# A change to a kernel

A Trainium2 kernel in raw Bass. Each change is traced through the code before it is run; then its result is given, and at the end why.

## The inputs

From the reference program:

~~~python
D_MODEL = 1024
BATCH = 1
SEQ = 1024
DEPTH = 1
CHUNK = 64
POOL_WIDTH = 1024
POOL_WINDOWS = (2, 4, 8, 16)
POOL_GROUPS = len(POOL_WINDOWS)
POOL_GROUP_WIDTH = POOL_WIDTH // POOL_GROUPS
HGRN_WIDTH = 1024
HGRN_EXPAND = 128
HGRN_HEADS = HGRN_WIDTH // HGRN_EXPAND
HGRN_HEAD_V = HGRN_WIDTH // HGRN_HEADS
MIX_WIDTH = POOL_WIDTH + HGRN_WIDTH
IN_WIDTH = 2 * POOL_WIDTH + 4 * HGRN_WIDTH
EPS = 1e-6
MIX_WIDTH_2 = D_MODEL
HEAD_DIM = 64
ATTN_WIDTH = MIX_WIDTH_2 // 2
ATTN_HEADS = ATTN_WIDTH // HEAD_DIM
SGU_WIDTH = MIX_WIDTH_2 - ATTN_WIDTH
SGU_GROUP_DIM = 64
SGU_GROUPS = SGU_WIDTH // SGU_GROUP_DIM
SGU_CHUNK = 128
DILATED_PATTERNS = ((128, 1), (512, 4), (2048, 16))
BLOCK_Q = 128
ROPE_THETA = 500000.0
ROT_DIM = HEAD_DIM // 4
ROT_HALF = ROT_DIM // 2
D_FF = ((8 * D_MODEL // 3 + 255) // 256) * 256
IN_PROJ_WIDTH = 3 * ATTN_WIDTH + 2 * SGU_WIDTH
RMS_EPS = 1e-6
LN_EPS = 1e-5
_drawn_inputs = setup_inputs
def setup_inputs(seed=0):
    out = dict(first_inputs(seed))
    for name, value in second_inputs(seed + 1).items():
        if name != "x":
            out[name + "_2"] = value
    return out
def setup_inputs(seed=0):
    import zlib
    import numpy as np
    out = dict(_drawn_inputs(seed))
    spreads = {}
    factors = {'ada_b': 3.178,
     'pool_scale': 12.975,
     'hgrn_norm_w': 10.055,
     'sgu_ln_gain_2': 6.401,
     'sgu_ln_bias_2': 35.819}
    for name, (base, spread) in spreads.items():
        noise = np.random.default_rng([zlib.crc32(name.encode()), seed]).standard_normal(out[name].shape)
        drawn = base * np.exp(spread * noise) if base else spread * noise
        out[name] = __import__('jax').numpy.asarray(drawn.astype(out[name].dtype))
    for name, factor in factors.items():
        out[name] = (out[name] * factor).astype(out[name].dtype)
    return out
~~~

## The kernel

This version passes the check below. Parts that the changes do not touch are left out, as marked.

~~~python
import math
from contextlib import ExitStack
import numpy as np
import concourse.bass as bass
import concourse.mybir as mybir
F32 = mybir.dt.float32
F32R = mybir.dt.float32r
I32 = mybir.dt.int32
ACT = mybir.ActivationFunctionType
ALU = mybir.AluOpType
AX = mybir.AxisListType
P = 128
D = 1024
S = 1024
KT = D // P
NT = S // P
HALF = 512
PAGE = 1024
HEADS = 8
SPANS = [64, 32, 16, 8, 4]
BASE = 4
NL = len(SPANS)
POOL_WINDOWS = (2, 4, 8, 16)
GROUPS = 4
# ... lines 25 to 34 left out
EPS = 1e-6
# ... lines 36 to 42 left out
VEC = [("ada_b", 24), ("norm_pre_w", 8), ("pool_scale", 8), ("hgrn_lower_bounds", 8),
# ... lines 44 to 46 left out
for _name, _n in VEC:
    VROW[_name] = VROWS
    VROWS += _n
# ... lines 50 to 56 stand in the diff
PRODUCTS = ["A11", "S2", "S1", "S3", "A22", "A12", "S4"]
FIRST_PRODUCTS = ["A11", "A12", "S2", "S1", "S3", "A22", "S4"]
NPR = len(PRODUCTS)
OUT = {name: a + 1 for a, name in enumerate(("U2", "U3", "C22", "U4", "C21", "C11", "C12"))}
READ_BY = {"S2": "U2", "S1": "U4", "S3": "U3", "A22": "C21", "A12": "C11", "S4": "C12"}
W_SLOT = {"A11": 0, "S2": 1, "S1": 2, "A12": 3, "S3": 4, "A22": 5, "S4": 6}
X_OF = {"A11": "B11", "S2": "T2", "S1": "T1", "S3": "T3", "A22": "T4", "A12": "B21", "S4": "B22"}
BANK_OF = {name: b for b, name in enumerate(FIRST_PRODUCTS)}
DOWN = ["P1", "P2", "P6", "P7", "P5", "P4", "P3"]
DJ = FT // 2
# ... lines 67 to 75 left out
for _n in range(D_P7, D_P6 + DJ):
    for _name, _n0 in (("P7", D_P7), ("P6", D_P6)):
        if 0 <= _n - _n0 < DJ:
# ... lines 79 to 84 stand in the diff
    return [(n, DOWN[n // DJ], n % DJ) for n in range(DN)]
TASKS = 11
SPAN_TASK = [4, 5, 7, 8, 9]
# ... lines 88 to 91 left out
B_IQ, B_IK, B_IV, B_IU, B_IVS = [IN2_BLOCKS.index(_b) for _b in range(5)]
# ... lines 93 to 100 stand in the diff
MIX2_ORDER = [4, 5, 6, 7, 0, 1, 2, 3]
def program(nc, ap):
    ctx = ExitStack()
    with ctx:
        def sb(name, shape, dt=F32):
            return ctx.enter_context(nc.sbuf_tensor(name, shape, dt))
        def sem(name):
            return ctx.enter_context(nc.semaphore(name))
        h_hi = sb("h_hi", [P, KT, S], F32R)
        h_hi_at = nc.sbuf_base - KT * S * 4
# ... lines 111 to 116 stand in the diff
        arena_at = nc.sbuf_base - 27 * PAGE * 4
# ... lines 118 to 122 left out
        psum = ctx.enter_context(nc.psum_tensor("psum", [P, 8, HALF], F32))
        def rounded_pages(name, i, n):
            return nc.alloc_sbuf_tensor_at(name, [P, n * PAGE], F32R, offset=arena_at + i * PAGE * 4)
# ... lines 126 to 129 left out
        def page(i, n=1):
            return arena[:, i * PAGE:(i + n) * PAGE]
        def tiles(i, n=NT):
            return page(i, n).rearrange("p (t c) -> p t c", c=PAGE)
# ... lines 134 to 137 left out
        def col(name, i=0, n=1):
            return cols[:, VROW[name] + i:VROW[name] + i + n]
# ... lines 140 to 146 left out
        ss = st[:, 56:72]
# ... lines 148 to 155 left out
        ms_half0 = st[:, 136:144]
        ms_pair = [st[:, 144 + 4 * i:148 + 4 * i] for i in range(2)]
        rstd_pair = [st[:, 152 + 4 * i:156 + 4 * i] for i in range(2)]
# ... lines 159 to 173 left out
        PW = [23, 19]
# ... lines 175 to 183 stand in the diff
        ROPE_T = [page(23)[:, 0:512], page(23)[:, 512:1024], page(26)[:, 0:512]]
# ... lines 185 to 198 left out
        b_tile = {"B21": [b21[:, j, :] for j in range(DJ)], "B12": [b12[:, j, :] for j in range(DJ)], "B22": b22,
                  "B11": [w_raw[:, j // 2, (j % 2) * HALF:(j % 2 + 1) * HALF] for j in range(8)]
                  + [b21[:, 11, :], b12[:, 11, :], page(2)[:, HALF:]]}
        a_ring = [halves(19, 1)[:, 0, :], halves(19, 1)[:, 1, :], halves(23, 1)[:, 0, :], halves(23, 1)[:, 1, :]]
        XB, XA = tiles(10, 4), tiles(4, 4)
# ... lines 204 to 223 left out
        x_mid = [nc.dram_tensor(f"x_mid{i}", [NT, P, D], F32, kind="Internal").ap() for i in range(2)]
        act_op = nc.dram_tensor("act_op", [NPR, DJ, P, HALF], F32, kind="Internal").ap()
        raw_in = [sem(f"raw_in{i}") for i in range(RAW)]
        w_rounded, w_ready, w_used = sem("w_rounded"), sem("w_ready"), sem("w_used")
        c_in, const_in, vec_in, pos_in, row_in = sem("c_in"), sem("const_in"), sem("vec_in"), sem("pos_in"), sem("row_in")
        x_in = [sem(f"x_in{t}") for t in range(NT)]
        ada_in = [sem(f"ada_in{i}") for i in range(4)]
        gate_in, gate_acc = sem("gate_in"), sem("gate_acc")
# ... lines 232 to 234 left out
        ss_done, ms_done, sqrt_done, rstd_done = sem("ss_done"), sem("ms_done"), sem("sqrt_done"), sem("rstd_done")
        xn_done, tr_full, hi_done, lo_tmp, lo_done = (sem("xn_done"), sem("tr_full"), sem("hi_done"),
                                                      sem("lo_tmp"), sem("lo_done"))
        whole_done = sem("whole_done")
        sig_done, gsig_done, g_done, vt_done, q_done = (sem("sig_done"), sem("gsig_done"), sem("g_done"),
                                                        sem("vt_done"), sem("q_done"))
# ... lines 241 to 247 left out
        v_done, kd_done, pick_done, s_done = sem("v_done"), sem("kd_done"), sem("pick_done"), sem("s_done")
        sq_done, ln_done, rs_done, o1_done, o_done = (sem("sq_done"), sem("ln_done"), sem("rs_done"),
                                                      sem("o1_done"), sem("o_done"))
        pu_done, pgs_done, pg_done, win_step, pd_done, pm_full, pmix_done, pw_in, rc_in = (
            sem("pu_done"), sem("pgs_done"), sem("pg_done"), sem("win_step"), sem("pd_done"), sem("pm_full"),
            sem("pmix_done"), sem("pw_in"), sem("rc_in"))
        sp_hi, sp_lo, yb_full, ycp_done, ysq_done = (sem("sp_hi"), sem("sp_lo"), sem("yb_full"),
                                                     sem("ycp_done"), sem("ysq_done"))
        sum_done, res_done, spilled = sem("sum_done"), sem("res_done"), [sem("spilled0"), sem("spilled1")]
# ... lines 257 to 274 left out
        b_in = [(s_, 32) for s_ in ada_in] + [(bias_in, 16), (freq_in, 16)]
        b22_taken, t_sum, t_rounded = sem("b22_taken"), sem("t_sum"), sem("t_rounded")
# ... lines 277 to 287 stand in the diff
            ada_v = ap["ada_w"][0].rearrange("(k p) n -> k p n", p=P)
            def load_ada(k):
                sp.dma_start(page(ADA + 2 * (k % 4), 2), ada_v[k][:, 0:2 * D]).then_inc(ada_in[k % 4], 16)
            sp.dma_start(c_col, ap["c"].rearrange("a (k p) -> p (a k)", p=P), allow_slow_non_contiguous=True).then_inc(c_in, 16)
# ... lines 292 to 309 left out
            def slot_tm(s):
                return w_raw[:, s, :].rearrange("p (k c) -> p k c", c=HALF)
            def load(s, dst, src):
                sp.dma_start(dst, src).then_inc(raw_in[s], 16)
# ... lines 314 to 321 left out
            with sp.Fori(1, HEADS) as h:
                for s, c in enumerate((C_F, C_GH, C_V, C_Q)):
                    sp.wait_ge(w_ready, 4 * h + s - 3)
                    load(s, slot_fm(s), w_in_fm[h + c])
            for i, g in enumerate(G_ORDER):
# ... lines 327 to 339 stand in the diff
                    load(s, slot_tm(s), w_in2_tm[blk][s])
            for n in range(2):
                for s in range(4):
                    sp.wait_ge(w_ready, U_OUT2 + 4 * n + s - 3)
# ... lines 344 to 410 left out
                sp.dma_start(b_tile["B11"][j], down_b[0][0][:, j, :]).then_inc(b_in[0][0], 16)
# ... lines 412 to 417 left out
            for n in range(6, DN):
# ... lines 419 to 425 left out
                if n in (59, 70):
                    x, t0 = (XB, 0) if n == 59 else (XA, 4)
# ... lines 428 to 436 left out
        def _(pool):
            unit_scale = ones[:].rearrange("p (a n) -> p a n", a=1).to_broadcast([P, KT, P])
            def split(u, s, landed, after):
                c = s % 2
                raw = w_raw[:, s, :]
                pool.wait_ge(raw_in[s], landed)
                if after is not None:
                    pool.wait_ge(*after)
                pool.tensor_tensor(w_hi[:, c, :].rearrange("p (a n) -> p a n", n=P), raw.rearrange("p (a n) -> p a n", n=P),
                                   unit_scale, ALU.mult).then_inc(w_rounded, 1)
                pool.wait_ge(w_rounded, u + 1)
                pool.tensor_tensor(w_lo[:, c, :], raw, w_hi[:, c, :].bitcast(F32), ALU.subtract).then_inc(w_ready, 1)
# ... lines 449 to 458 stand in the diff
            A11, A12, A21, A22 = [a_raw(name, 0) for name in ("A11", "A12", "A21", "A22")]
            TT(s_raw["S1"], A21, A22, ALU.add).then_inc(s0_done, 1)
            TT(s_raw["S3"], A21, A11, ALU.subtract).then_inc(s0_done, 1)
# ... lines 462 to 470 left out
            for q, name in enumerate(FIRST_PRODUCTS):
                if q == 4:
                    pool.wait_ge(tr_full, T_BASE[4] + KT)
                hi, lo = w_slot(name)
# ... lines 475 to 496 left out
        def _(pe):
# ... lines 498 to 512 left out
            def tm_rows(c, kk, k, t, start, stop):
                xh = h_hi[:, k, t * P:(t + 1) * P]
                xl = h_lo[:, k, t * P:(t + 1) * P]
                wh = w_hi[:, c, kk * HALF:(kk + 1) * HALF]
                wl = w_lo[:, c, kk * HALF:(kk + 1) * HALF]
                pe.matmul(psum[:, t, :], xh, wh, start=start, stop=False)
                pe.matmul(psum[:, t, :], xh, wl, start=False, stop=False)
                return pe.matmul(psum[:, t, :], xl, wh, start=False, stop=stop)
# ... lines 521 to 534 left out
            def transpose_half(n, half, ks, src=None):
                for k in ks:
                    i = T_BASE[n] + KT * (1 - half) + k
                    if i - T_BASE[n] >= 4:
                        taken(i - 3)
                    for a in range(4):
                        t = 4 * half + a
                        mm = pe.transpose(psum[:, half_bank(n, half) + k % 4, a * P:(a + 1) * P], (Y if src is None else src)[:, t, k * P:(k + 1) * P], ident[:])
                    mm.then_inc(tr_full, 1)
# ... lines 544 to 709 left out
            head(HEADS - 1, pool_half)
            for g in range(1, GROUPS):
                for j in range(4):
                    pool_unit(g, j)
# ... lines 714 to 732 stand in the diff
                    if last:
                        mm.then_inc(w_used, 1)
# ... lines 735 to 779 stand in the diff
            pe.wait_ge(xn_done, 2 * NT)
            transpose_half(1, 0, range(4))
            ready(U_IN2 + 1)
# ... lines 783 to 867 left out
            tm_block(U_OUT2, range(4), yb_full, None)
# ... lines 869 to 875 stand in the diff
                pe.matmul(o, wh[:, at], xh, start=(k == 0), stop=False)
                pe.matmul(o, wh[:, at], xl, start=False, stop=False)
                return pe.matmul(o, wl[:, at], xh, start=False, stop=(k == 3))
# ... lines 879 to 958 left out
        def _(act):
            A = act.activation
            def copy(out, in_):
                return A(out, in_, ACT.Copy)
# ... lines 963 to 977 left out
            def take_hi_half(n, half, mul):
                for k in range(KT):
                    act.wait_ge(tr_full, T_BASE[n] + KT * (1 - half) + k + 1)
                    A(h_hi[:, k, half * HALF:(half + 1) * HALF], psum[:, half_bank(n, half) + k % 4, :], ACT.Identity,
                      scale=mul(k)).then_inc(hi_done, 1)
# ... lines 983 to 1113 left out
                pool_in(1, j)
# ... lines 1115 to 1129 stand in the diff
                    act.wait_ge(ysq_done, 16 * e + 8 * n + i)
                A((page(24)[:, 0:HALF], JUNK3)[e], psum[:, t, :], ACT.Square,
                  accum_out=ss[:, 8 * n + t:8 * n + t + 1]).then_inc(ysq_done, 1)
            def half0_squares(e, u_last):
                for t in range(NT):
                    y_square(e, 0, t, t, u_last)
# ... lines 1136 to 1144 left out
            def take_b22(mul):
                take_p1(0, 0)
                act.wait_ge(spilled_a, 16 * 4)
                for k in range(4):
                    act.wait_ge(tr_full, T_BASE[4] + KT + 2 * k + 2)
                    src = psum[:, 4 + (2 * k + 1) % 4, :]
                    A(r22[:, k, :], src, ACT.Identity, scale=mul(k + 4)).then_inc(b22_taken, 1)
                    A(x_hi["B22"][:, k, :], src, ACT.Identity, scale=mul(k + 4)).then_inc(b22_taken, 1)
                    for a, (name, raw) in enumerate((("T1", r11), ("T2", t2_raw), ("T3", r22))):
                        act.wait_ge(t_sum, 4 * k + a + 1)
                        copy(x_hi[name][:, k, :], raw[:, k, :]).then_inc(t_rounded, 1)
                act.wait_ge(spilled[1], 16 * 4)
                for k in range(4):
                    act.wait_ge(t_sum, 4 * k + 4)
                    copy(x_hi["T4"][:, k, :], r21[:, k, :]).then_inc(t_rounded, 1)
            def residual_pairs(e, u_last, done, n, mul):
                for r in range(5):
                    if r < 4:
                        for a, t in enumerate(PAIRS[r]):
                            y_square(e, 1, 2 * r + a, t, u_last)
# ... lines 1165 to 1173 stand in the diff
                        act.wait_ge(rstd_done, M_RES[e] + r + 1)
                        A(Y[:, t, :], XR[:, t, :], ACT.Identity, scale=rstd_pair[r % 2][:, 3:4]).then_inc(xn_done, 1)
                    if r < 4:
                        for a, t in enumerate(PAIRS[r]):
                            act.wait_ge(res_done, NT * e + 2 * r + a + 1)
# ... lines 1179 to 1197 stand in the diff
            act.dma_start(LN_ROWS[:, 512:1024], ap["sgu_ln_bias_2"][0].partition_broadcast(P)).then_inc(lnrow_in, 16)
# ... lines 1199 to 1337 left out
        def _(dve):
# ... lines 1339 to 1357 left out
            def take_lo_half(n, half, mul):
                for k in range(KT):
                    dve.wait_ge(hi_done, T_BASE[n] + KT * (1 - half) + k + 1)
                    at = h_hi[:, k, half * HALF:(half + 1) * HALF].bitcast(F32)
                    STT(h_lo[:, k, half * HALF:(half + 1) * HALF], psum[:, half_bank(n, half) + k % 4, :], mul(k), at,
                        ALU.mult, ALU.subtract).then_inc(lo_done, 1)
# ... lines 1364 to 1580 left out
            def pool_out(g):
                for dt in range(2):
                    dve.wait_ge(pm_full, 2 * g + dt + 1)
                    dve.wait_ge(pg_done, 2 * g + dt + 1)
                    m = mixp[2 * G_ORDER[g] + dt]
                    STT(m, two_banks(2 + dt), col("pool_scale", 2 * G_ORDER[g] + dt), m, ALU.mult, ALU.mult).then_inc(pmix_done, 1)
# ... lines 1587 to 1593 left out
            for g in range(1, GROUPS):
                for c in range(2):
                    window(g, c)
# ... lines 1597 to 1609 stand in the diff
                    TT(y(t), psum[:, t, :], row[:, 0:HALF], ALU.mult).then_inc(ycp_done, 1)
                TS(ms_half0, ss[:, 0:NT], 1.0 / D, EPS, ALU.mult, ALU.add).then_inc(sum_done, 1)
            def take_b11(mul):
# ... lines 1613 to 1617 left out
            def take_b22(mul):
# ... lines 1619 to 1634 left out
            def residual_pairs(e, done, y, row, n=None, mul=None):
                for r in range(5 if n is not None else 4):
                    m, rs = ms_pair[r % 2], rstd_pair[r % 2]
                    if r < 4:
# ... lines 1639 to 1645 stand in the diff
                        dve.wait_ge(ss_done, done + 2 * r)
                        t0 = PAIRS[r - 1][0]
                        x = TS(m[:, 2:4], ss[:, t0:t0 + 2], 1.0 / D, EPS, ALU.mult, ALU.add)
                    x.then_inc(ms_done, 1)
                    dve.wait_ge(sqrt_done, M_RES[e] + r + 1)
# ... lines 1651 to 1659 stand in the diff
                        TS(Y[:, t, :], XR[:, t, :], rs[:, 2:3], None, ALU.mult).then_inc(xn_done, 1)
                    if r < 4:
                        for a, t in enumerate(PAIRS[r]):
                            dve.wait_ge(x_in[t], 16 * (e + 2))
                            dve.wait_ge(ycp_done, 16 * e + NT + 2 * r + a + 1)
                            w0 = 0
                            for yy in y(t):
                                w = yy.shape[-1]
# ... lines 1668 to 1682 stand in the diff
            tril = page(25)[:, 0:P].rearrange("p (a j) -> p a j", a=1).to_broadcast([P, SGU_G, P])
# ... lines 1684 to 1712 left out
            def vs_norm():
# ... lines 1714 to 1723 left out
                TT(vs_b, vs_b, row3[0], ALU.mult).then_inc(lnorm, 1)
# ... lines 1725 to 1730 stand in the diff
                    else:
                        dve.wait_ge(w_used, U_IN2 + 4 * b + 4)
                    if scale is None:
                        dve.tensor_copy(dst[:, t, :], psum[:, t, :]).then_inc(in2_free, 1)
# ... lines 1735 to 1891 left out
                B11, B12, B21, B22 = [b_tile[x][j] for x in ("B11", "B12", "B21", "B22")]
# ... lines 1893 to 1908 left out
            def out_sum(p, t):
                bank = psum[:, 4 * (p % 2) + t, :]
# ... lines 1911 to 1927 left out
                else:
                    dve.wait_ge(sums_out, OUT0 + D_OUT["C22"] + 2 * t + 2)
                    TT(c12[:, t, :], bank, c12[:, t, :], ALU.add).then_inc(sums_out, 1)
            def by_row(y, t, half, i):
                dve.wait_ge(ysq_done, 32 + i + 1)
# ... lines 1933 to 1939 stand in the diff
                dve.reciprocal(rstd[:, t:t + 1], ms[:, t:t + 1]).then_inc(rstd_done, 1)
                dve.wait_ge(rstd_done, M_RES[2] + i + 1)
                dve.wait_ge(x_in[t], 16 * 4)
                dve.wait_ge(ycp_done, n_cp)
# ... lines 1944 to 2025 left out
~~~

## The check

Each version is built for the chip and then run in the instruction-level simulator with its race detector on. The run must end, and the outputs must be finite and agree with the reference within bounds. A version can fail by a data race, a semaphore race, a deadlock, NaN or inf, wrong values, a read of memory that it has not written, or a refusal by the build. The simulator fills memory that was never written with NaN and refuses most reads of bytes that still belong to an earlier tile.

## Change 1, to the kernel above

~~~diff
--- before.py
+++ after.py
@@ -50,7 +50,7 @@
 U_HGRN = 0
 U_POOL = U_HGRN + 4 * HEADS
 U_OUT = U_POOL + 4 * GROUPS
-U_IN2 = U_OUT + 16
+U_IN2 = U_OUT
 U_OUT2 = U_IN2 + 20
 U_DOWN = U_OUT2 + 8
 RAW = 4
@@ -79,6 +79,22 @@
             D_SUM[_name, _n - _n0] = len(D_SUM) + 1
 for _j in range(DJ):
     D_SUM["P5", _j], D_SUM["P4", _j] = 2 * DJ + _j + 1, 3 * DJ + _j + 1
+O_PRODUCTS = ["P1", "P7", "P6", "P5", "P4", "P3", "P2"]
+OJ = 8
+ON = NPR * OJ
+O_TAIL = 2
+O_BASE = 8
+O_LANDED = {"B11": 0, "B12": 2, "B22": 4, "B21": 6}
+O_TILE = {"P1": "B11", "P7": "B12", "P6": "B11", "P5": "B12", "P4": "B11", "P3": "B22", "P2": "B21"}
+O_POOL = {"S3": 0, "S1": OJ, "S2": 2 * OJ, "T4": 3 * OJ, "S4": 4 * OJ}
+O_DVE = {"T3": 0, "T2": OJ, "T1": 2 * OJ}
+O_T3, O_T2, O_T1 = 4, 12, 20
+O_S1, O_S2, O_T4, O_S4 = 4, 12, 24, 34
+O_C = {"X": 0, "U2": 4, "U3": 8, "C22": 12, "U4": 16, "C21": 20, "C12": 24, "C11": 28}
+O_BANKS = {2: None, 3: "U2", 4: "C22", 5: "C21", 6: "C12"}
+YB0 = ON - O_TAIL + 4
+def out_steps():
+    return [(n, O_PRODUCTS[n // OJ], n % OJ) for n in range(ON)]
 def hi_count(n, of_b):
     return HI0 + (n + 1 + 4 * of_b if n < 4 else 2 * n + 1 + of_b)
 def down_steps():
@@ -93,8 +109,8 @@
 N_SGU, N_SGU_SQ, N_SGU_NORM = 8, 17, 28
 T_ORDER = [4, 5, 6, 7, 0, 1, 2, 3]
 PAIRS = [T_ORDER[2 * _r:2 * _r + 2] for _r in range(NT // 2)]
-M_NORM, M_LN, M_SGU, M_ATT = 0, 6, 7, 8
-M_RES = [1, 9, 14]
+M_NORM, M_LN, M_SGU, M_ATT = 0, 7, 8, 9
+M_RES = [1, 10, 15]
 T_BASE = [0, 2 * KT, 4 * KT, 5 * KT, 6 * KT]
 T_END = 8 * KT
 T_SLOTS = {2: [2, 3, 1], 3: [2, 3, 0, 1]}
@@ -111,6 +127,7 @@
         h_lo = sb("h_lo", [P, KT, S], F32R)
         h_lo_at = nc.sbuf_base - KT * S * 4
         w_raw = sb("w_raw", [P, RAW, 1024])
+        w_raw_at = nc.sbuf_base - RAW * 1024 * 4
         w_hi = sb("w_hi", [P, 2, 1024], F32R)
         w_lo = sb("w_lo", [P, 2, 1024], F32R)
         arena = sb("arena", [P, 27 * PAGE])
@@ -175,9 +192,23 @@
         RC = 20
         gate_row = page(GATE_ROW)
         mixp = [page(MIX + i) for i in range(16)]
-        mix_ring = mixp[8:] + mixp[:8]
         Y = tiles(16)
         XR = tiles(0)
+        XO = tiles(8)
+        o_c = {"C11": Y[:, 0:4, 0:HALF], "C12": Y[:, 0:4, HALF:], "C21": Y[:, 4:8, 0:HALF], "C22": Y[:, 4:8, HALF:]}
+        o_raw = {"A11": [page(8 + j)[:, 0:HALF] for j in range(OJ)], "A21": [page(8 + j)[:, HALF:] for j in range(OJ)],
+                 "A12": [page(j)[:, 0:HALF] for j in range(OJ)], "A22": [page(j)[:, HALF:] for j in range(OJ)]}
+        spare = nc.alloc_sbuf_tensor_at("spare", [P, KT * S], F32, offset=h_hi_at).rearrange("p (k c) -> p k c", c=S)
+        spare_lo = nc.alloc_sbuf_tensor_at("spare_lo", [P, KT * S], F32, offset=h_lo_at).rearrange("p (k c) -> p k c", c=S)
+        o_raw["S3"] = [spare[:, j, 0:HALF] for j in range(OJ)]
+        ob = {"B11": spare[:, :, HALF:], "B12": spare_lo[:, :, HALF:], "B22": spare_lo[:, :, 0:HALF], "B21": spare[:, :, 0:HALF]}
+        O_A = {"P1": "A11", "P7": "S3", "P6": "A11", "P5": "A21", "P4": "A22", "P3": "A22", "P2": "A12"}
+        oa_ring = nc.alloc_sbuf_tensor_at("oa_ring", [P, RAW * 1024], F32R, offset=w_raw_at).rearrange("p (s e c) -> p s e c", e=2, c=HALF)
+        oa_last = rounded_pages("oa_last", 0, 8).rearrange("p (i e h c) -> p i e h c", e=2, h=2, c=HALF)
+        def out_a(n):
+            return [oa_ring[:, n % 4, e, :] if n < ON - 4 else oa_last[:, n % 4, e, 1, :] for e in range(2)]
+        def out_b(n):
+            return [x[:, n % 4 // 2, n % 2 * HALF:(n % 2 + 1) * HALF] for x in (w_hi, w_lo)]
         vs_b, u_b, v_b, q_b, k_b = [page(4 * i, 4).rearrange("p (t c) -> p t c", c=ATT) for i in range(5)]
         SPAT, SPAT_T = 20, 21
         ROPE = page(22)
@@ -277,11 +308,17 @@
         x_ready = {"T1": sem("t1_ready"), "T2": sem("t2_ready"), "T3": sem("t3_ready"), "T4": sem("t4_ready"),
                    "B22": sem("b22_ready")}
         ln2_done = sem("ln2_done")
+        o_step, o_hi, oa_lo, ob_lo, o_ssum, o_tsum, o_sums, o_p1 = (yb_full, sp_hi, sp_lo, pu_done, pgs_done, pg_done, pd_done, gsig_done)
+        ob_in = [(c_in, 16), (const_in, 32), (vec_in, 16 * len(VEC)), (gate_in, 16 * KT), (rc_in, 16), (pw_in, 32), (pos_in, 16)]
+        def landed_b(name, j):
+            s_, base = ob_in[O_LANDED[name] + (j // 4 if name != "B21" else 0)]
+            return s_, base + (32 if name != "B21" else 64)
         block = ctx.enter_context(nc.Block())
         fm = lambda w: w[0].rearrange("(k p) (f c) -> f p k c", p=P, c=P)
         tm = lambda w: w[0].rearrange("(j k p) (n c) -> n j p k c", k=2, p=P, c=HALF)
         w_in_fm, gate_fm, up_fm = fm(ap["w_in"]), fm(ap["w_gate_2"]), fm(ap["w_up_2"])
-        w_out_tm, w_in2_tm, w_out2_tm = tm(ap["w_out"]), tm(ap["w_in_2"]), tm(ap["w_out_2"])
+        w_in2_tm, w_out2_tm = tm(ap["w_in_2"]), tm(ap["w_out_2"])
+        out_w = ap["w_out"][0].rearrange("(g j p) (n c) -> g n p j c", g=2, p=P, c=HALF)
         down_b = ap["w_down_2"][0].rearrange("(j e p) (n c) -> e n p j c", e=2, p=P, c=HALF)
         @block.sync
         def _(sp):
@@ -327,13 +364,22 @@
                 for s in range(4):
                     sp.wait_ge(w_ready, U_POOL + 4 * i + s - 3)
                     load(s, slot_fm(s), w_in_fm[2 * g + s // 2 + (C_U, C_G)[s % 2]])
-            for n in range(2):
-                for j in range(8):
-                    sp.wait_ge(w_ready, U_OUT + 8 * n + j - 3)
-                    load(j % RAW, slot_tm(j % RAW), w_out_tm[n][(j + 4) % 8])
-            for t in range(NT):
-                sp.wait_ge(sp_lo, 24 + t + 1)
-                sp.dma_start(XR[:, t, :], ap["x"][0, t * P:(t + 1) * P, :]).then_inc(x_in[t], 16)
+            def load_out(name, j):
+                q = O_LANDED[name] + (j // 4 if name != "B21" else 0)
+                sp.dma_start(ob[name][:, j:j + 2, :], out_w[int(name[1] == "1")][int(name[2] == "2")][:, j:j + 2, :]).then_inc(ob_in[q][0], 16)
+            sp.wait_ge(w_used, U_OUT)
+            for j in range(0, OJ, 2):
+                load_out("B11", j)
+            for j in range(0, OJ, 2):
+                load_out("B12", j)
+                load_out("B22", j)
+            sp.wait_ge(o_step, 2 * OJ)
+            for j in range(0, OJ, 2):
+                load_out("B21", j)
+            sp.wait_ge(o_ssum, O_BASE + O_POOL["S4"] + OJ)
+            for t in T_ORDER:
+                sp.dma_start(XO[:, t, :], ap["x"][0, t * P:(t + 1) * P, :]).then_inc(x_in[t], 16)
+            sp.wait_ge(o_step, ON - 4)
             for b, blk in enumerate(IN2_BLOCKS):
                 for s in range(4):
                     sp.wait_ge(w_ready, U_IN2 + 4 * b + s - 3)
@@ -449,10 +495,58 @@
             pool.wait_ge(ones_set, 1)
             for s in range(4):
                 split(s, s, 16, None if s < 2 else (w_used, s - 1))
-            with pool.Fori(1, U_DOWN // 4) as i:
+            with pool.Fori(1, U_OUT // 4) as i:
                 for s in range(4):
                     split(4 * i + s, s, 16 * i + 16, (w_used, 4 * i + s - 1))
             TT = pool.tensor_tensor
+            def a_sum(name, j):
+                A11, A12, A21, A22 = [o_raw[x][j] for x in ("A11", "A12", "A21", "A22")]
+                if name == "S3":
+                    out, x, y, op = o_raw["S3"][j], A21, A11, ALU.subtract
+                elif name == "S1":
+                    pool.wait_ge(o_ssum, O_BASE + O_POOL["S3"] + j + 1)
+                    out, x, y, op = A21, A21, A22, ALU.add
+                elif name == "S2":
+                    pool.wait_ge(oa_lo, j + 1)
+                    pool.wait_ge(o_ssum, O_BASE + O_POOL["S1"] + j + 1)
+                    out, x, y, op = A11, A21, A11, ALU.subtract
+                else:
+                    pool.wait_ge(oa_lo, 4 * OJ + j + 1)
+                    pool.wait_ge(o_ssum, O_BASE + O_POOL["S2"] + j + 1)
+                    out, x, y, op = A22, A12, A11, ALU.subtract
+                TT(out, x, y, op).then_inc(o_ssum, 1)
+            def t4_sum(j):
+                pool.wait_ge(*landed_b("B21", j))
+                pool.wait_ge(ob_lo, O_BASE + 2 * OJ + j + 1)
+                pool.wait_ge(o_tsum, O_BASE + O_DVE["T1"] + j + 1)
+                TT(ob["B11"][:, j, :], ob["B11"][:, j, :], ob["B21"][:, j, :], ALU.subtract).then_inc(o_ssum, 1)
+            pool.wait_ge(w_used, U_OUT)
+            pool.wait_ge(o_done, HEADS)
+            for j in range(4):
+                a_sum("S3", j)
+            for n, name, j in out_steps():
+                pool.wait_ge(o_hi, 2 * n + 2)
+                hi, lo = out_b(n)
+                TT(lo, ob[O_TILE[name]][:, j, :], hi.bitcast(F32), ALU.subtract).then_inc(ob_lo, 1)
+                if n < 4:
+                    a_sum("S3", 4 + n)
+                if 0 <= n - O_S1 < OJ:
+                    if n == O_S1:
+                        pool.wait_ge(pmix_done, 8)
+                    a_sum("S1", n - O_S1)
+                if 0 <= n - O_S2 < OJ:
+                    a_sum("S2", n - O_S2)
+                if 0 <= n - O_T4 < OJ:
+                    t4_sum(n - O_T4)
+                if 0 <= n - O_S4 < OJ:
+                    a_sum("S4", n - O_S4)
+            for s in range(4):
+                if s < 2:
+                    pool.wait_ge(o_step, (ON - O_TAIL, YB0)[s])
+                split(U_IN2 + s, s, 16 * (U_IN2 // 4) + 16, (w_used, U_IN2 + s - 1))
+            with pool.Fori(U_IN2 // 4 + 1, U_DOWN // 4) as i:
+                for s in range(4):
+                    split(4 * i + s, s, 16 * i + 16, (w_used, 4 * i + s - 1))
             for s in range(2):
                 pool.wait_ge(raw_in[s], 16 * (U_DOWN // 4 + 1))
             pool.wait_ge(tr_full, T_BASE[4])
@@ -714,19 +808,45 @@
                     if g == 1 and j < 2:
                         (task_o, task_ms)[j](HEADS - 1)
                 pool_mix(g - 1)
-            pool_mix(GROUPS - 1)
-            def ring_unit(u, s0, c, slot, start, last, e, n):
-                pe.wait_ge(w_ready, u + 1)
-                for kk in range(2):
-                    pe.wait_ge(sp_lo, s0 + kk + 1)
-                    for t in range(NT):
-                        if start and kk == 0 and n:
-                            pe.wait_ge(ycp_done, 16 * e + 8 * (n - 1) + t + 1)
-                        mm = tm_rows(c, kk, 2 * slot + kk, t, start and kk == 0, last and kk == 1)
-                        if last and kk == 1 and t < NT - 1:
-                            mm.then_inc(yb_full, 1)
-                mm.then_inc(w_used, 1)
-            def by_tokens(units, row_tiles, s_last):
+            def out_tile(n, j, t):
+                at = slice(t * P, (t + 1) * P)
+                ah, al = out_a(n)
+                bh, bl = out_b(n)
+                o = psum[:, 4 * (n // OJ % 2) + t, :]
+                pe.matmul(o, ah[:, at], bh, start=(j == 0), stop=False)
+                pe.matmul(o, ah[:, at], bl, start=False, stop=False)
+                return pe.matmul(o, al[:, at], bh, start=False, stop=(j == OJ - 1))
+            def out_operands(n):
+                pe.wait_ge(oa_lo, n + 1)
+                pe.wait_ge(ob_lo, O_BASE + n + 1)
+            pe.wait_ge(pg_done, 2 * GROUPS)
+            for n, name, j in out_steps():
+                if n == 2:
+                    pool_mix(GROUPS - 1)
+                if n == OJ:
+                    pe.wait_ge(pmix_done, 8)
+                if n == 2 * OJ:
+                    pe.wait_ge(o_p1, O_BASE + 4)
+                elif j == 0 and n > 2 * OJ:
+                    pe.wait_ge(o_sums, O_BASE + O_C[{3: "X", 4: "U3", 5: "U4", 6: "C21"}[n // OJ]] + 4)
+                if n < ON - O_TAIL:
+                    out_operands(n)
+                    for t in range(4):
+                        mm = out_tile(n, j, t)
+                    mm.then_inc(o_step, 1)
+                if n == ON - 5:
+                    pe.wait_ge(o_sums, O_BASE + O_C["C12"] + 4)
+                    pe.wait_ge(xn_done, NT + 4)
+                    transpose_half(1, 1, range(4))
+                if n == ON - 3:
+                    transpose_half(1, 1, range(4, KT))
+            for n in range(ON - O_TAIL, ON):
+                out_operands(n)
+            for t in range(4):
+                for n in range(ON - O_TAIL, ON):
+                    mm = out_tile(n, n % OJ, t)
+                mm.then_inc(o_step, 1)
+            def by_tokens(units, row_tiles):
                 def rows(q, t, last):
                     for kk in range(2):
                         mm = tm_rows(units[q][0], kk, row_tiles[2 * q + kk], t, False, q == 1 and kk == 1)
@@ -735,45 +855,19 @@
                     elif q == 1:
                         mm.then_inc(yb_full, 1)
                 pe.wait_ge(w_ready, units[0][1] + 1)
-                if s_last is not None:
-                    pe.wait_ge(sp_lo, s_last - 2)
                 for t in T_ORDER[:4]:
                     rows(0, t, False)
                 pe.wait_ge(w_ready, units[1][1] + 1)
-                if s_last is not None:
-                    pe.wait_ge(sp_lo, s_last)
                 for t in T_ORDER[:4]:
                     rows(1, t, False)
                 for t in T_ORDER[4:]:
                     for q in range(2):
                         rows(q, t, t == T_ORDER[-1])
-            def stage_ring(e, U0, s_base, per):
-                for n in range(2):
-                    j0 = per * n
-                    tail = 2 if n else 1
-                    lead = 1 + (per - 1 - tail) % 2
-                    mid = per - lead - tail
-                    for q in range(lead):
-                        j = j0 + q
-                        ring_unit(U0 + j, s_base + 2 * j, (U0 + j) % 2, j % 2, q == 0, False, e, n)
-                    with pe.Fori(0, mid // 2) as i:
-                        for a in range(2):
-                            j = j0 + lead + a
-                            ring_unit(2 * i + (U0 + j), 4 * i + (s_base + 2 * j), (U0 + j) % 2, j % 2, False, False, e, n)
-                    j = j0 + per - tail
-                    if n == 0:
-                        ring_unit(U0 + j, s_base + 2 * j, (U0 + j) % 2, j % 2, False, True, e, n)
-                    else:
-                        by_tokens([((U0 + j + q) % 2, U0 + j + q) for q in range(2)],
-                                  [2 * ((j + q) % 2) + kk for q in range(2) for kk in range(2)], s_base + 2 * j + 4)
-            stage_ring(0, U_OUT, 0, 8)
             def tm_half(j, half):
                 for kk in range(2):
                     for t in range(4 * half, 4 * half + 4):
                         mm = tm_rows(j % 2, kk, 2 * j + kk, t, j == 0 and kk == 0, False)
                 return mm
-            pe.wait_ge(xn_done, NT + 4)
-            transpose_half(1, 1, range(KT))
             taken(T_BASE[1] + KT)
             ready(U_IN2)
             tm_half(0, 1)
@@ -869,7 +963,7 @@
             def y_free(t):
                 pe.wait_ge(ycp_done, 16 + t + 1)
             tm_block(U_OUT2 + 4, (0, 1), None, y_free)
-            by_tokens([(q % 2, U_OUT2 + 6 + q) for q in range(2)], [4, 5, 6, 7], None)
+            by_tokens([(q % 2, U_OUT2 + 6 + q) for q in range(2)], [4, 5, 6, 7])
             def gu_k(name, k):
                 (wh, wl), xh, xl = w_slot(name), x_hi[X_OF[name]][:, k, :], x_lo[X_OF[name]][:, k, :]
                 o, at = psum[:, BANK_OF[name], :], slice(k * P, (k + 1) * P)
@@ -1115,15 +1209,9 @@
             for g in range(2, GROUPS):
                 for j in range(4):
                     pool_in(g, j)
-            def ring_hi(s0, u0, srcs, j0=0):
-                for a, src in enumerate(srcs):
-                    j = j0 + a // 2
-                    if a % 2 == 0 and j >= 2:
-                        act.wait_ge(w_used, u0 + j - 1)
-                    copy(h_hi[:, 2 * (j % 2) + a % 2, :], src).then_inc(sp_hi, 1)
             def y_square(e, n, i, t, u_last):
                 if i < NT - 1:
-                    act.wait_ge(yb_full, 14 * e + 7 * n + i + 1)
+                    act.wait_ge(yb_full, YB0 + 7 * n + i + 1)
                 else:
                     act.wait_ge(w_used, u_last)
                 if 16 * e + 8 * n + i:
@@ -1165,9 +1253,7 @@
                     act.wait_ge(ms_done, M_RES[e] + r + 1)
                     q = ms_pair[r % 2][:, (0 if r < 4 else 2):(4 if r else 2)]
                     A(q, q, ACT.Sqrt).then_inc(sqrt_done, 1)
-                    if r == 3 and n == 1:
-                        take_hi_half(n, 1, mul)
-                    elif r == 3:
+                    if r == 3:
                         take_b11(mul)
                     if r:
                         t = PAIRS[r - 1][1]
@@ -1179,19 +1265,83 @@
                             act.wait_ge(ss_done, done + 2 * r + a)
                             A(page(25), XR[:, t, :], ACT.Square, accum_out=ss[:, t:t + 1]).then_inc(ss_done, 1)
                             act.dma_start(x_mid[e][t], XR[:, t, :]).then_inc(spilled_a if e and r < 2 else spilled[e], 16)
-                if n == 1:
-                    take_hi_half(n, 0, mul)
+                take_b22(mul)
+            def out_hi(n, name, j):
+                if n >= 4:
+                    act.wait_ge(o_step, n - 3)
+                if name == "P4" and j == 0:
+                    act.wait_ge(pmix_done, 8)
+                x = {"P7": "S3", "P6": "S2", "P5": "S1", "P3": "S4"}.get(name)
+                if x is not None:
+                    act.wait_ge(o_ssum, O_BASE + O_POOL[x] + j + 1)
+                copy(out_a(n)[0], o_raw[O_A[name]][j]).then_inc(o_hi, 1)
+                t = {"P7": "T3", "P6": "T2", "P5": "T1"}.get(name)
+                if t is not None:
+                    act.wait_ge(o_tsum, O_BASE + O_DVE[t] + j + 1)
+                elif name == "P4":
+                    act.wait_ge(o_ssum, O_BASE + O_POOL["T4"] + j + 1)
                 else:
-                    take_b22(mul)
+                    act.wait_ge(*landed_b(O_TILE[name], j))
+                copy(out_b(n)[0], ob[O_TILE[name]][:, j, :]).then_inc(o_hi, 1)
+            def out_square(name, t, i, col_):
+                act.wait_ge(o_sums, O_BASE + O_C[name] + (2 * t + 1 if name == "C22" else t + 1))
+                if i:
+                    act.wait_ge(ysq_done, i)
+                A(page(24)[:, 0:HALF], o_c[name][:, t, :], ACT.Square, accum_out=ss[:, col_:col_ + 1]).then_inc(ysq_done, 1)
+            def out_root(r):
+                act.wait_ge(ms_done, M_RES[0] + r + 1)
+                q = ms_pair[r % 2][:, (2 if r in (2, 5) else 0):(2 if r in (0, 3) else 4)]
+                A(q, q, ACT.Sqrt).then_inc(sqrt_done, 1)
+            def out_xn(r, pair):
+                t = PAIRS[pair][1]
+                act.wait_ge(rstd_done, M_RES[0] + r + 1)
+                A(Y[:, t, :], XO[:, t, :], ACT.Identity, scale=rstd_pair[r % 2][:, 3:4]).then_inc(xn_done, 1)
+            def out_x(pair):
+                for a, t in enumerate(PAIRS[pair]):
+                    act.wait_ge(res_done, 2 * pair + a + 1)
+                    act.wait_ge(ss_done, NT + 2 * pair + a)
+                    A(page(25), XO[:, t, :], ACT.Square, accum_out=ss[:, t:t + 1]).then_inc(ss_done, 1)
+                    act.dma_start(x_mid[0][t], XO[:, t, :]).then_inc(spilled[0], 16)
             act.wait_ge(w_used, U_OUT)
+            act.wait_ge(w_ready, U_OUT)
             act.wait_ge(o_done, HEADS)
-            ring_hi(0, U_OUT, mix_ring[:8])
-            act.wait_ge(pmix_done, 8)
-            ring_hi(8, U_OUT, mix_ring[8:], 4)
-            ring_hi(16, U_OUT, mix_ring[:2], 8)
-            half0_squares(0, U_OUT + 8)
-            ring_hi(18, U_OUT, mix_ring[2:], 9)
-            residual_pairs(0, U_OUT + 16, NT, 1, lambda k: col("pre_mix_norm_2", k))
+            for n, name, j in out_steps():
+                out_hi(n, name, j)
+                if 11 <= n < 15:
+                    act.wait_ge(o_step, OJ)
+                    act.wait_ge(pm_full, 8)
+                    copy(o_c["C11"][:, n - 11, :], psum[:, n - 11, :]).then_inc(o_p1, 1)
+                if 38 <= n < 42:
+                    out_square("C22", n - 38, n - 38, 4 + n - 38)
+                if 44 <= n < 48:
+                    out_square("C21", n - 44, 4 + n - 44, NT + 4 + n - 44)
+                if n == 46:
+                    out_root(0)
+                if n == 48:
+                    out_x(0)
+                if n == 50:
+                    out_root(1)
+                    out_xn(1, 0)
+                    out_x(1)
+                if n == 53:
+                    out_root(2)
+                    out_xn(2, 1)
+                if 52 <= n:
+                    out_square("C12", n - 52, 8 + n - 52, n - 52)
+            mul = lambda k: col("pre_mix_norm_2", k)
+            take_hi_half(1, 1, mul)
+            out_square("C11", 0, 12, NT)
+            out_square("C11", 1, 13, NT + 1)
+            out_root(3)
+            out_square("C11", 2, 14, NT + 2)
+            out_square("C11", 3, 15, NT + 3)
+            out_x(2)
+            out_root(4)
+            out_xn(4, 2)
+            out_x(3)
+            out_root(5)
+            out_xn(5, 3)
+            take_hi_half(1, 0, mul)
             act.wait_ge(tr_full, T_BASE[2])
             act.wait_ge(ss_done, 16)
             act.dma_start(LN_ROWS[:, 0:512], ap["sgu_ln_gain_2"][0].partition_broadcast(P)).then_inc(lnrow_in, 16)
@@ -1597,13 +1747,6 @@
                     if g > 1 or c:
                         pool_gate(g, c)
                 pool_out(g - 1)
-            pool_out(GROUPS - 1)
-            def ring_lo(s0, u0, srcs, j0=0):
-                for a, src in enumerate(srcs):
-                    j = j0 + a // 2
-                    k = 2 * (j % 2) + a % 2
-                    dve.wait_ge(sp_hi, s0 + a + 1)
-                    TT(h_lo[:, k, :], src, h_hi[:, k, :].bitcast(F32), ALU.subtract).then_inc(sp_lo, 1)
             def half0_rows(e, y, row):
                 for t in range(NT):
                     dve.wait_ge(ysq_done, 16 * e + t + 1)
@@ -1639,7 +1782,7 @@
                         for a, t in enumerate(PAIRS[r]):
                             dve.wait_ge(ysq_done, 16 * e + NT + 2 * r + a + 1)
                             TT(y(t)[-1][:, -HALF:], psum[:, t, :], row[:, HALF:D], ALU.mult).then_inc(ycp_done, 1)
-                        dve.wait_ge(sum_done, e + 1)
+                        dve.wait_ge(sum_done, 3)
                         t0 = PAIRS[r][0]
                         x = STT(m[:, 0:2], ss[:, NT + t0:NT + t0 + 2], 1.0 / D, ms_half0[:, t0:t0 + 2], ALU.mult, ALU.add)
                     if r and n is not None:
@@ -1651,9 +1794,7 @@
                     cs = slice(0 if r < 4 else 2, 4 if r and n is not None else 2)
                     dve.reciprocal(rs[:, cs], m[:, cs]).then_inc(rstd_done, 1)
                     dve.wait_ge(rstd_done, M_RES[e] + r + 1)
-                    if r == 3 and n == 1:
-                        take_lo_half(n, 1, mul)
-                    elif r == 3 and n is not None:
+                    if r == 3 and n is not None:
                         take_b11(mul)
                     if r and n is not None:
                         t = PAIRS[r - 1][0]
@@ -1668,15 +1809,143 @@
                                 x = STT(XR[:, t, w0:w0 + w], yy, rs[:, a:a + 1], XR[:, t, w0:w0 + w], ALU.mult, ALU.add)
                                 w0 += w
                             x.then_inc(res_done, 1)
-                if n == 1:
-                    take_lo_half(n, 0, mul)
-                elif n is not None:
+                if n is not None:
                     take_b22(mul)
-            ring_lo(0, U_OUT, mix_ring)
-            ring_lo(16, U_OUT, mix_ring[:2], 8)
-            half0_rows(0, lambda t: Y[:, t, 0:HALF], gate_row)
-            ring_lo(18, U_OUT, mix_ring[2:], 9)
-            residual_pairs(0, NT, lambda t: [Y[:, t, :]], gate_row, 1, lambda k: col("pre_mix_norm_2", k))
+            def out_lo(n, name, j):
+                dve.wait_ge(o_hi, 2 * n + 1)
+                hi, lo = out_a(n)
+                TT(lo, o_raw[O_A[name]][j], hi.bitcast(F32), ALU.subtract).then_inc(oa_lo, 1)
+            def t_sum_out(name, j):
+                B11, B12, B22 = [ob[x][:, j, :] for x in ("B11", "B12", "B22")]
+                if name == "T3":
+                    dve.wait_ge(*landed_b("B12", j))
+                    dve.wait_ge(*landed_b("B22", j))
+                    out, x, y = B12, B12, B22
+                elif name == "T2":
+                    dve.wait_ge(ob_lo, O_BASE + j + 1)
+                    dve.wait_ge(o_tsum, O_BASE + O_DVE["T3"] + j + 1)
+                    out, x, y = B11, B11, B12
+                else:
+                    dve.wait_ge(ob_lo, O_BASE + OJ + j + 1)
+                    dve.wait_ge(o_tsum, O_BASE + O_DVE["T2"] + j + 1)
+                    out, x, y = B12, B22, B11
+                TT(out, x, y, ALU.subtract).then_inc(o_tsum, 1)
+            def product_sum(p, t):
+                bank = psum[:, 4 * (p % 2) + t, :]
+                c11_, c12_, c21_, c22_ = [o_c[x][:, t, :] for x in ("C11", "C12", "C21", "C22")]
+                dve.wait_ge(o_step, (p + 1) * OJ if p < NPR - 1 else ON - O_TAIL + t + 1)
+                if p == 1:
+                    dve.wait_ge(o_p1, O_BASE + t + 1)
+                    TT(c21_, bank, c11_, ALU.add).then_inc(o_sums, 1)
+                elif p == 2:
+                    TT(c12_, bank, c11_, ALU.add).then_inc(o_sums, 1)
+                elif p == 3:
+                    dve.wait_ge(o_sums, O_BASE + O_C["U3"] + t + 1)
+                    TT(c22_, bank, c21_, ALU.add).then_inc(o_sums, 1)
+                    TT(c12_, bank, c12_, ALU.add).then_inc(o_sums, 1)
+                elif p == 4:
+                    TT(c21_, c21_, bank, ALU.subtract).then_inc(o_sums, 1)
+                elif p == 5:
+                    dve.wait_ge(o_sums, O_BASE + O_C["C22"] + 2 * t + 2)
+                    TT(c12_, bank, c12_, ALU.add).then_inc(o_sums, 1)
+                else:
+                    TT(c11_, bank, c11_, ALU.add).then_inc(o_sums, 1)
+            def u3_sum(t):
+                c21_ = o_c["C21"][:, t, :]
+                TT(c21_, psum[:, t, :], c21_, ALU.add).then_inc(o_sums, 1)
+            def out_row(name, t, i):
+                half = int(name[2]) - 1
+                dve.wait_ge(ysq_done, i + 1)
+                TT(o_c[name][:, t, :], o_c[name][:, t, :], gate_row[:, half * HALF:(half + 1) * HALF], ALU.mult).then_inc(ycp_done, 1)
+            def first_half(t0, n_sq):
+                dve.wait_ge(ysq_done, n_sq)
+                TS(ms_half0[:, t0:t0 + 4], ss[:, t0:t0 + 4], 1.0 / D, EPS, ALU.mult, ALU.add).then_inc(sum_done, 1)
+            def out_ms(r, y, x):
+                m = ms_pair[r % 2]
+                if y is not None:
+                    dve.wait_ge(sum_done, y // 2 + 1)
+                    t0 = PAIRS[y][0]
+                    w = STT(m[:, 0:2], ss[:, NT + t0:NT + t0 + 2], 1.0 / D, ms_half0[:, t0:t0 + 2], ALU.mult, ALU.add)
+                if x is not None:
+                    dve.wait_ge(ss_done, NT + 2 * x + 2)
+                    t0 = PAIRS[x][0]
+                    w = TS(m[:, 2:4], ss[:, t0:t0 + 2], 1.0 / D, EPS, ALU.mult, ALU.add)
+                w.then_inc(ms_done, 1)
+            def out_rstd(r, y, x):
+                m, rs = ms_pair[r % 2], rstd_pair[r % 2]
+                dve.wait_ge(sqrt_done, M_RES[0] + r + 1)
+                cs = slice(0 if y is not None else 2, 4 if x is not None else 2)
+                dve.reciprocal(rs[:, cs], m[:, cs]).then_inc(rstd_done, 1)
+                dve.wait_ge(rstd_done, M_RES[0] + r + 1)
+                if x is not None:
+                    t = PAIRS[x][0]
+                    TS(Y[:, t, :], XO[:, t, :], rs[:, 2:3], None, ALU.mult).then_inc(xn_done, 1)
+                if y is not None:
+                    for a, t in enumerate(PAIRS[y]):
+                        dve.wait_ge(x_in[t], 32)
+                        dve.wait_ge(ycp_done, 4 * (y // 2) + 4 + 2 * y + a + 1)
+                        STT(XO[:, t, :], Y[:, t, :], rs[:, a:a + 1], XO[:, t, :], ALU.mult, ALU.add).then_inc(res_done, 1)
+            dve.wait_ge(o_done, HEADS)
+            for n, name, j in out_steps():
+                out_lo(n, name, j)
+                if n == 5:
+                    pool_out(GROUPS - 1)
+                if 0 <= n - O_T3 < OJ:
+                    t_sum_out("T3", n - O_T3)
+                if 0 <= n - O_T2 < OJ:
+                    t_sum_out("T2", n - O_T2)
+                if 0 <= n - O_T1 < OJ:
+                    t_sum_out("T1", n - O_T1)
+                if 19 <= n < 23:
+                    product_sum(1, n - 19)
+                if 27 <= n < 29:
+                    product_sum(2, 2 * (n - 27))
+                    product_sum(2, 2 * (n - 27) + 1)
+                if 29 <= n < 31:
+                    u3_sum(2 * (n - 29))
+                    u3_sum(2 * (n - 29) + 1)
+                if 35 <= n < 39:
+                    product_sum(3, n - 35)
+                if 39 <= n < 43:
+                    out_row("C22", n - 39, n - 39)
+                if n == 42:
+                    first_half(4, 4)
+                if 43 <= n < 47:
+                    product_sum(4, n - 43)
+                if 45 <= n < 49:
+                    out_row("C21", n - 45, 4 + n - 45)
+                if n == 46:
+                    out_ms(0, 0, None)
+                if n == 47:
+                    out_rstd(0, 0, None)
+                if n == 49:
+                    out_ms(1, 1, 0)
+                if n == 50:
+                    out_rstd(1, 1, 0)
+                if 51 <= n < 53:
+                    product_sum(5, 2 * (n - 51))
+                    product_sum(5, 2 * (n - 51) + 1)
+                if n == 52:
+                    out_ms(2, None, 1)
+                if n == 53:
+                    out_rstd(2, None, 1)
+                if n == 54:
+                    out_row("C12", 0, 8)
+                    out_row("C12", 1, 9)
+            mul = lambda k: col("pre_mix_norm_2", k)
+            take_lo_half(1, 1, mul)
+            out_row("C12", 2, 10)
+            out_row("C12", 3, 11)
+            first_half(0, 12)
+            for a in range(2):
+                for t in (2 * a, 2 * a + 1):
+                    product_sum(6, t)
+                    out_row("C11", t, 12 + t)
+                out_ms(3 + a, 2 + a, 2 if a else None)
+                out_rstd(3 + a, 2 + a, 2 if a else None)
+            out_ms(5, None, 3)
+            out_rstd(5, None, 3)
+            take_lo_half(1, 0, mul)
             dve.wait_ge(spat_in, 32)
             dve.wait_ge(tr_full, T_BASE[2])
             sp3 = page(SPAT).rearrange("p (g j) -> p g j", g=SGU_G)
@@ -1725,6 +1994,8 @@
                 dve.wait_ge(lnorm, 2)
                 TT(vs_b, vs_b, row3[1], ALU.add).then_inc(ln2_done, 1)
             def in2_copy(b, dst, scale):
+                if b == 0:
+                    dve.wait_ge(spilled[0], 16 * NT)
                 for t in range(NT):
                     if t < NT - 1:
                         dve.wait_ge(in2_full, 7 * b + t + 1)
@@ -1933,7 +2204,7 @@
                 TT(y[:, t, :], y[:, t, :], ROW_F[:, half * HALF:(half + 1) * HALF], ALU.mult).then_inc(ycp_done, 1)
             def token_ms(i, t, late, n_sq):
                 dve.wait_ge(ysq_done, 32 + n_sq)
-                dve.wait_ge(sum_done, 4)
+                dve.wait_ge(sum_done, 5)
                 STT(ms[:, t:t + 1], ss[:, late:late + 1], 1.0 / D, ms_half0[:, t:t + 1], ALU.mult, ALU.add).then_inc(ms_done, 1)
             def token_out(i, t, x, y, n_cp):
                 dve.wait_ge(sqrt_done, M_RES[2] + i + 1)
~~~

### Trace

1. The diff, hunk by hunk.
   - Constants: `U_IN2 = U_OUT`, so 16 w_out units leave the stream. There are new Strassen tables with ON = 56, O_TAIL = 2, O_BASE = 8 and YB0 = 58. `M_NORM, M_LN, M_SGU, M_ATT` and `M_RES` shift by one.
   - Storage: `oa_ring` lies over w_raw, `spare`/`spare_lo` over h_hi/h_lo, `oa_last` over pages 0-7, XO over pages 8-15 and `o_c` over Y (pages 16-23).
   - Semaphores reused: yb_full, sp_hi, sp_lo, pu_done, pgs_done, pg_done, pd_done, gsig_done; the load semaphores c_in to pos_in.
   - SP: B and x loads. Pool: lo parts, S sums, T4, split tail. PE: 56 steps, early transposes.
   - ACT: hi parts, squares, roots. DVE: lo parts, T sums, product sums, rows, residual. Last, `sum_done` thresholds and a `spilled[0]` wait.

2. Unit counts. U_OUT = 32 + 16 = 48 = U_IN2. The Pool Fori runs to 12, leaving each raw slot at 12 loads. The split of U_IN2+s waits for `16 * (U_IN2 // 4) + 16` = 208, the 13th load. SP's `w_ready` threshold 48+0-3 = 45 is already met. The counts agree.

3. yb_full: 54 steps give 54, and the tail loop adds four, making 58 = YB0. `y_square` for e=1 waits from YB0+7+1 when n=1 and matches the second of the two groups of seven. `sum_done`: two from `first_half`, one for e=1, two later, so 3 and 5 agree. M_RES[0] = 1 with six rounds ends at 7 = M_LN. Agrees.

4. Does the w_raw overlay meet a live reader? ACT waits `w_used, U_OUT` and `w_ready, U_OUT`, so Pool has read the last raw slot. Slots recycle on `act.wait_ge(o_step, n - 3)`. SP refills after `o_step` 52, and n ≥ 52 uses `oa_last`. At n=52 that writes the upper halves of pages 0 and 1 (A22), last read at n=41; `o_step` 49 covers it. w_hi/w_lo slot 0 last serves n=53 and is released at 54; slot 1 serves n=55 and is released at 58. Closed.

5. In-place sums.
   - S2 over A11 waits `oa_lo` j+1, and P1's lo follows its hi. S1 over A21 waits S3, and `pmix_done` 8 covers A22. S4 over A22 waits P4's lo.
   - T2 over B11 waits `ob_lo` 8+j+1, T1 over B12 waits 16+j+1, T4 over B11 waits 24+j+1.
   - B21 lands on S3 after `o_step` 16, when P7 (n = 8 to 15) is finished. x lands on pages 8-15 after all S4 sums.
   - Each overwrite follows its last reader.

6. PSUM. Products alternate between banks 0-3 and 4-7. The p=2 start waits `o_p1` 12, p=3 waits X+4, p=4 waits U3+4, p=5 waits U4+4, p=6 waits C21+4. `pool_mix(3)` at n=2 uses two-bank pairs from bank 4, and n=8 waits `pmix_done` 8. PE takes banks 0-3 only after `pg_done` 8. Closed on the printed lines.

7. Can the interleaved queues block?
   - n=5: DVE's `pool_out` needs PE's pool_mix at n=2; ACT's hi(5) needs `o_step` 2. Pool waits at n=4 for pmix, and its lo parts 0 and 1 are already issued. It proceeds.
   - n=51: PE waits `xn_done` NT+4, supplied by ACT at n=53, which needs `o_step` 50; PE has already reached 52.
   - n=53: transposes 4-7 need ACT after its n=55, which needs `o_step` 52; PE has 54. It proceeds.

8. Residual order. C22 rows are ycp 1-4, C21 5-8, C12 9-12, C11 13-16. For y=0, a=0 the threshold is 4*0+4+0+0+1 = 5; for y=2 it is 4+4+4+1 = 13. The ss columns are reused by x squares only after `first_half` and `res_done`. Closed.

9. Reused semaphores. Which engine raises each, and is the old series finished before the new one begins? `pg_done` and `pd_done` look like DVE series, and their new increments are on DVE too. The Trainium skill (PSUM page) states that the ScalarE, VectorE and GpSimdE queues are strict FIFO. `gsig_done` gets `o_p1` from ACT, after `w_used` 48 and the `out_hi` steps. `pu_done` gets Pool's `ob_lo`, after `pool.wait_ge(o_hi, 2 * n + 2)`, which follows ACT's last `pool_in(g, j)`. These four hold if the omitted helpers raise them as their names and order suggest.

10. `pgs_done` gets `o_ssum`, raised by Pool: `TT(out, x, y, op).then_inc(o_ssum, 1)`. The first four raises come before the step loop, behind only
    `pool.wait_ge(w_used, U_OUT)` and `pool.wait_ge(o_done, HEADS)`.
    Slot order `(C_U, C_G)[s % 2]` makes pool unit (3,3), the 48th, a gate unit. Its `w_used` increment comes from PE, and the gate's sigmoid reads that unit's PSUM, so the eighth old `pgs_done` increment (base 8 by O_BASE) can only come after the matmuls that raise `w_used` to 48. `o_done` 8 belongs to head 7, whose `task_o` is issued at g=1, and orders nothing here.

11. Run by hand. `w_used` = 48 releases both ACT's sigmoid of unit (3,3) and Pool's S3 j=0. With `pgs_done` at 7, Pool's first increment makes 8 without the sigmoid. DVE's gate for g=3, c=1 would wait for 8 and could then read a sigmoid tile that is not ready. Does a line put Pool behind ACT? The first `o_hi` wait comes after the four S3 sums. Architecturally the Trainium skill (big-picture page) says engines run in parallel and synchronise only through semaphores. Nothing printed closes it. The waiting line in `pool_gate` is left out, though the name, O_BASE and `pool_out`'s count of 2g+dt+1 fit it.

12. Load semaphores: each receives 32 (two DMAs), or 64 for B21, and is awaited at the whole sum, so a partial count cannot pass. The old `pw_in` and `rc_in` waits are left out; their bases 32 and 16 should be reached early.

13. Weighing. Storage, banks, thresholds and queue order close. The remaining fault is `pgs_done` carrying Pool's S3 increments beside the unfinished sigmoid series, so that a wait for 8 can be met by either engine. It is a matter of order rather than of one timing, so a race check should see it even where ACT is faster. A read of the gate tile would follow from it, so the semaphore comes first. The forecast is a semaphore race, with doubt because the helper is not printed.

Verdict before the run: it fails with a semaphore race (chance of passing: 36 in 100).

### Result

The version failed with a semaphore race.

~~~text
SemaphoreRace: DVE (I-10895) waits for semaphore $181 pgs_done >= 8, which can be met by Activation (I-8036) (incremented it to 8) and also by Pool (I-720) (incremented it to 9), Pool (I-721) (incremented it to 10), Pool (I-722) (incremented it to 11), Pool (I-723) (incremented it to 12): on hardware the wait may pass after either.
~~~

## Trying a fix

Steps 10 and 11 found it: Activation's old `pgs_done` increment to 8 is unordered with Pool's four S3 sums, 9 to 12. Pool must first wait for `O_BASE`. The B loads reuse seven semaphores with the same slip possible, so SP waits for their bases.

~~~diff
--- before.py
+++ after.py
@@ -369,4 +369,6 @@
                 sp.dma_start(ob[name][:, j:j + 2, :], out_w[int(name[1] == "1")][int(name[2] == "2")][:, j:j + 2, :]).then_inc(ob_in[q][0], 16)
             sp.wait_ge(w_used, U_OUT)
+            for s_, base in ob_in:
+                sp.wait_ge(s_, base)
             for j in range(0, OJ, 2):
                 load_out("B11", j)
@@ -523,4 +525,5 @@
             pool.wait_ge(w_used, U_OUT)
             pool.wait_ge(o_done, HEADS)
+            pool.wait_ge(o_ssum, O_BASE)
             for j in range(4):
                 a_sum("S3", j)
~~~

Pool's increments 9 to 12 now come after Activation's increment to 8, which DVE's wait counts, so they cannot meet that wait early. Activation's pool stage needs none of the S3 sums, and the bases on SP must be reached for `landed_b` anyway, so no cycle appears. The remaining risk is a second race or a storage fault in this large change, hidden until now by the first message and resting on lines left out. Chance of passing: 66 in 100.

The patched version passed the check.

The pass confirms that `pool.wait_ge(o_ssum, O_BASE)` cures the reported fault, though the patched version was not run on a chip. It gives up any overlap of the first four S3 sums with Activation's last old increments. The SP waits add order whose need rests on left-out waits, so that hunk is a guess, and no run tested it alone. Waiting on Pool for `pg_done` at `2 * GROUPS`, as PE does, is another candidate.

## Why change 1 failed

Where all increments are 1, as on `pgs_done`, an increment that a wait for at least a count did not count is safe only when it is ordered after that wait or after the increments that the wait counted. Before the change Pool did not raise `pgs_done` through `o_ssum`, so no such increment existed.

A chip would be exposed, as its engines run in parallel: DVE could pass its wait before Activation's eighth increment. That this increment marks the gate's sigmoid and that the wait guards the gate's read is inferred, since that code is left out.

The trace in hindsight. The forecast was right, and steps 10 and 11 decided it. The result settles that the wait exists and that Activation makes the eighth increment.

Step 10's "orders nothing here" holds for the fault at hand: `o_done` is a real wait, but it does not cover the sigmoid. Step 1 is false in a detail: `M_NORM` stays 0 and `M_RES[0]` stays 1, and only `M_LN`, `M_SGU`, `M_ATT` and the last two entries of `M_RES` shift by one.

Step 9 let `pu_done` through, and it holds on the printed order: Pool raises it only after ACT's `out_hi`. The patched version leaves it bound as it was and passes.

Step 12 awaits whole sums, which bears on the new waits but not on old waits for the bases. The patched version orders the loads after the bases, but no run shows that this was needed. Steps 6, 9, 10, 11 and 12 rested partly on left-out helpers.

To carry over. When a semaphore is reused, check for each old wait on it that every new increment is ordered after that wait or after the increments that the wait counts. This includes new increments issued before the new loop's first wait.
